# A change to a kernel

A Trainium2 kernel in raw Bass. Each change is traced through the code before it is run; then its result is given, and at the end why.

## The inputs

From the reference program:

~~~python
D_MODEL = 1024
BATCH = 1
SEQ = 256
DEPTH = 2
HEAD_DIM = 64
HEADS_A = 8
HEADS_B = 8
HEADS_C = 8
WIDTH = HEADS_A * HEAD_DIM
N_BRANCH = 3
ROPE_DIM = HEAD_DIM // 4
ROPE_THETA = 500000.0
MOBA_BLOCK = 256
MOBA_TOPK = 3
MOBA_Q_CHUNK = 32
IDX_HEADS = 8
IDX_DIM = 64
DSA_TOPK_MAX = 256
Q_BLOCK = 128
RMS_EPS = 1e-6
SECTION_SIZES = (
    WIDTH, WIDTH, WIDTH, WIDTH,
    WIDTH, WIDTH, WIDTH, WIDTH,
    WIDTH, WIDTH, WIDTH, WIDTH,
    IDX_HEADS * IDX_DIM, IDX_DIM, IDX_HEADS,
    HEADS_C,
    N_BRANCH * D_MODEL,
)
D_IN = sum(SECTION_SIZES)
SPLIT_POINTS = tuple(int(v) for v in np.cumsum(SECTION_SIZES)[:-1])
GRID_W = 64
CTX_LEN = 256
N_FOURIER_GROUPS = 4
FOURIER_GROUP_DIM = D_MODEL // 8
FOURIER_WIDTH = N_FOURIER_GROUPS * FOURIER_GROUP_DIM
N_SGU_HEADS = 4
SGU_HEAD_DIM = D_MODEL // 8
SGU_WIDTH = N_SGU_HEADS * SGU_HEAD_DIM
CHUNK = 128
EVEN_IN_WIDTH = FOURIER_WIDTH + 2 * SGU_WIDTH
EVEN_OUT_WIDTH = FOURIER_WIDTH + SGU_WIDTH
NA_HEADS = 16
def setup_inputs(seed=0):
    out = dict(first_inputs(seed))
    for name, value in second_inputs(seed + 1).items():
        if name != "x":
            out[name + "_2"] = value
    return out
def setup_inputs(seed=0):
    import zlib
    import numpy as np
    out = dict(_drawn_inputs(seed))
    spreads = {}
    factors = {'norm_gain': 3.842,
     'even_b_s_2': 3.418,
     'odd_q_g_2': 8.0,
     'odd_k_g_2': 8.0,
     'odd_rpb_2': 38.052,
     'ffn_conv_b_2': 8.0}
    for name, (base, spread) in spreads.items():
        noise = np.random.default_rng([zlib.crc32(name.encode()), seed]).standard_normal(out[name].shape)
        drawn = base * np.exp(spread * noise) if base else spread * noise
        out[name] = __import__('jax').numpy.asarray(drawn.astype(out[name].dtype))
    for name, factor in factors.items():
        out[name] = (out[name] * factor).astype(out[name].dtype)
    return out
~~~

## The kernel

This version passes the check below. Parts that the changes do not touch are left out, as marked.

~~~python
from contextlib import ExitStack
import numpy as np
import concourse.bass as bass
from concourse import mybir
F32 = mybir.dt.float32
F32R = mybir.dt.float32r
ALU = mybir.AluOpType
ACT = mybir.ActivationFunctionType
AX = mybir.AxisListType
P = 128
D = 1024
KC = D // P
SEQ = 256
CTX = 256
DEPTH = 2
# ... lines 16 to 18 left out
K_IDX0 = Q_IDX0 + 512
W_IDX0 = K_IDX0 + HD
MERGE0 = W_IDX0 + 16
D_FF = 2816
FC = D_FF // P
# ... lines 24 to 29 left out
DMA_SCRATCH = 16 * 1024
SBUF_BYTES = 224 * 1024
SLOTS = 4
UNIT = 2048
BANKS = 3
# ... lines 35 to 37 left out
AHEAD = 2
ROWS = {}
# ... lines 40 to 42 left out
    ROWS[_name] = _n
    _n += _count
VROWS = 384
# ... lines 46 to 85 left out
class Steps:
# ... lines 87 to 90 left out
        self.part = "start"
        self.layer = 0
    def step(self, *names):
        self.count[self.part] += 1
        for name in names:
            self.names[(self.part, name)] = self.count[self.part]
        return 1
# ... lines 98 to 108 left out
    def latest(self, *names):
        if self.part == "end":
            return max(self.at(x.lstrip("<"), before=x[0] == "<") for x in names)
        n = [self.known.get(("layer", x.lstrip("<")), 0) - (self.total("layer") if x[0] == "<" else 0) for x in names]
        return self.layer * self.total("layer") + (self.total("layer") + self.total("start") + max(n))
    def at(self, name, before=False):
        if before and self.part == "layer":
            return self.layer * self.total("layer") + (self.total("start") + self.known.get(("layer", name), 0))
        for part in (self.part, "layer", "start"):
            if (part, name) in self.known and not (before and part == "end"):
                return self.value(part, self.known[(part, name)])
        assert not self.known, name
        return 1
    def last(self):
        return self.value(self.part, self.count[self.part])
# ... lines 124 to 133 stand in the diff
    units += [("out", i) for i in range(4)]
    return units
BATCHES = [(x, qt, hg) for x in "iabc" for qt in range(2) for hg in range(2)]
def layer_order():
    order, ada = [], [0]
    def ada_unit(n=1):
        for _ in range(n):
            order.append(("ada", ada[0]))
# ... lines 142 to 154 stand in the diff
                order.append(("turn", k - 1, 1))
            if k < len(BATCHES):
                order.append(("scores", k))
        if n >= 5 and n % 2 == 1:
            if 4 <= k - 1 < len(BATCHES):
                order.append(("values", k - 1))
# ... lines 161 to 167 stand in the diff
            order.append(("csum",))
        if n in (3, 5):
# ... lines 170 to 175 stand in the diff
            order.append(("topk", 1, n - 11))
# ... lines 177 to 182 stand in the diff
    return order
ORDER = layer_order()
UNITS = [(kind, i) for what, *rest in ORDER if what == "unit" for kind, i in [rest]]
assert len(UNITS) % SLOTS == 0
JOBS = {}
# ... lines 188 to 196 left out
    order = [("final norm",), ("ctx",)]
# ... lines 198 to 243 left out
    for kind in ("nk", "nv"):
# ... lines 245 to 263 left out
    return 1 if kind in ("nq", "wo", "up1", "down0", "down1") else 2
END_JOBS = {}
# ... lines 266 to 270 left out
    if kind in ("f", "u", "vs", "nq", "nk", "nv"):
# ... lines 272 to 277 left out
def program(nc, ins, out, known):
    with ExitStack() as ctx:
        at = [DMA_SCRATCH]
        def sb(name, shape, dt=F32, offset=None):
            size = 4 * int(np.prod(shape[1:]))
            if offset is None:
                offset = at[0]
                at[0] += (size + 31) // 32 * 32
            return nc.alloc_sbuf_tensor_at(name, shape, dt, offset=offset)
        def bank(name, shape):
            return ctx.enter_context(nc.psum_tensor(name, shape, F32))
        def sem(name):
            return ctx.enter_context(nc.semaphore(name))
        raw = sb("raw", [P, SLOTS, UNIT])
        w_hi = sb("w_hi", [P, SLOTS, UNIT], F32R)
        w_lo = sb("w_lo", [P, SLOTS, UNIT], F32R, offset=DMA_SCRATCH)
        ada_raw = sb("ada_raw", [P, UNIT])
        ident = sb("ident", [P, P])
        ones = sb("ones", [P, P])
        vec = sb("vec", [P, VROWS])
# ... lines 298 to 300 left out
        x_t = sb("x_t", [P, KC, SEQ])
# ... lines 302 to 308 stand in the diff
        v = [sb(f"v{s}", [P, 2, WIDTH]) for s in range(2)]
# ... lines 310 to 314 left out
        turned = sb("turned", [P, 4, SEQ])
        scaled = sb("scaled", [P, 4, SEQ])
# ... lines 317 to 320 left out
        rope = sb("rope", [P, 2, SEQ])
# ... lines 322 to 328 left out
        w_small = sb("w_small", [P, KC, 80])
        w_small_lo = sb("w_small_lo", [P, KC, 80], F32R, offset=small_at)
        w_small_hi = sb("w_small_hi", [P, KC, 80], F32R)
        o_gated = sb("o_gated", [P, 2, 2, P])
# ... lines 333 to 338 stand in the diff
        add_parts = sb("add_parts", [P, 2])
        token_rstd1 = sb("token_rstd1", [P, 2])
        fbias = sb("fbias", [P, DEPTH, 8])
        fbias_now = sb("fbias_now", [P, 8])
        w_f = sb("w_f", [P, 2, 16])
# ... lines 344 to 353 left out
        at[0] = base
# ... lines 355 to 408 left out
        vec_in = qk[0][:, 0:2, :].rearrange("p a b -> p (a b)")[:, 0:VROWS].rearrange("p (a b) -> p a b", a=3)
# ... lines 410 to 412 left out
        bank_s = bank("bank_s", [P, 4, SEQ])
        bank_t = bank("bank_t", [P, 4, P])
        bank_o = bank("bank_o", [P, 512])
        bank_m = bank("bank_m", [P, 512])
        pe_steps, act_steps, dve_steps, pool_steps = (sem(f"{n}_steps") for n in ("pe", "act", "dve", "pool"))
        raw_loaded = [sem(f"raw_loaded{s}") for s in range(SLOTS)]
        ada_loaded = sem("ada_loaded")
        x_loaded = sem("x_loaded")
        consts_loaded = sem("consts_loaded")
        small_loaded = sem("small_loaded")
        stored = sem("stored")
        ctx_loaded = sem("ctx_loaded")
# ... lines 425 to 430 stand in the diff
        def enter(part, layer=0):
            for s in every:
                s.part, s.layer = part, layer
        def loaded(u, layer):
            return layer * (16 * len(UNITS) // SLOTS) + 16 * (u // SLOTS + 1)
# ... lines 436 to 438 left out
        for u, (kind, i) in enumerate(END_UNITS):
# ... lines 440 to 457 left out
        CONSTS = 6
        @block.sync
        def _(sp):
# ... lines 461 to 464 left out
            with sp.Fori(0, DEPTH) as layer:
                enter("layer", layer)
# ... lines 467 to 474 stand in the diff
                    sp.sem_inc(sp_passed, 1)
                    slot = raw[:, u % SLOTS, :]
# ... lines 477 to 481 left out
                    else:
# ... lines 483 to 488 left out
                        elif kind == "qi":
                            src = columns(Q_IDX0 + i * 256, 256)
                        else:
# ... lines 492 to 497 stand in the diff
                        sp.sem_inc(sp_passed, 1)
                        sp.dma_start(ada_raw[:, :].rearrange("p (c n) -> p c n", c=KC),
# ... lines 500 to 533 left out
        def _(pe):
# ... lines 535 to 540 stand in the diff
                        dst = [bank_s[:, 0:2, :], bank_s[:, 2:4, :], bank_o[:, :].rearrange("p (j t) -> p j t", j=2),
# ... lines 542 to 562 stand in the diff
                bank_m_read = []
                for what, *arg in ORDER:
# ... lines 565 to 575 stand in the diff
                        if kind == "out" and i == 0:
                            need.append("merged lo1")
                        for j in range(2 if kind == "branch" else 1):
# ... lines 579 to 584 left out
                            else:
                                pe.wait_ge(act_steps, act_.at(f"empty{b3}", before=k < BANKS))
# ... lines 587 to 603 stand in the diff
                                        for n, (w, a) in enumerate(((wl, ah), (wh, al), (wh, ah))):
                                            last = nc.tensor.matmul(ov[:, m, :], w[:, c, m0:m0 + P], a[:, a0 + c, :],
                                                                    start=c == 0 and n == 0,
                                                                    stop=c == kcs - 1 and n == 2)
                            last.then_inc(pe_steps, pe_.step(f"job{k}", f"unit{u}"))
# ... lines 609 to 614 stand in the diff
                        b3 = (k - BANKS) % len(JOBS)
# ... lines 616 to 626 left out
                    elif what == "ada turn":
# ... lines 628 to 654 stand in the diff
                        last.then_inc(pe_steps, pe_.step("small"))
# ... lines 656 to 661 stand in the diff
                        for t in range(2):
                            last = nc.tensor.matmul(bank_o[:, t * 16:t * 16 + 16], small_rows[:, t * P:t * P + P],
# ... lines 664 to 740 left out
            for what, *arg in END:
                if what == "unit":
# ... lines 743 to 748 left out
# ... lines 749 to 755 stand in the diff
                        a_ready = [f"h2 lo{tag} {c}" for c in range(KC)]
                    if kind == "eo":
                        ah, al = f_hi, f_lo
# ... lines 759 to 967 left out
        def _(act):
            enter("start")
            act.sem_inc(act_steps, act_.total("layer") or 1)
# ... lines 971 to 973 left out
            act.dma_start(pick[:, :], ins["pick"]).then_inc(consts_loaded, 16)
            act.dma_start(add_parts[:, :], ins["add_parts"]).then_inc(consts_loaded, 16)
# ... lines 976 to 996 stand in the diff
            act.wait_ge(dve_steps, dve_.at("s"))
            for s in range(2):
                nc.scalar.activation(s_cols[:, :, s], s_f[:, s, :], ACT.Copy, scale=0.5
                                     ).then_inc(act_steps, act_.step("s cols"))
# ... lines 1001 to 1016 stand in the diff
                            if kind == "qi":
                                dst = qk[1][:, 2 * i:2 * i + 2, :]
# ... lines 1019 to 1037 left out
                            act.wait_ge(pe_steps, pe_.at(f"job{k}"))
# ... lines 1039 to 1044 stand in the diff
                    elif what == "ada":
# ... lines 1046 to 1048 left out
                        nc.scalar.activation(ada_row[:, i % 2, :], bank_g[k % BANKS][:, 0:256], ACT.Copy
                                             ).then_inc(act_steps, act_.step(f"empty{k}", f"ada row{i}"))
                    elif what == "squares":
# ... lines 1052 to 1072 stand in the diff
                        nc.scalar.activation(small_rows, bank_m[0:80, 0:SEQ], ACT.Copy
                                             ).then_inc(act_steps, act_.step("small rows"))
# ... lines 1075 to 1129 left out
            def high(u):
                n = size(END_UNITS[u][0])
                act.wait_ge(raw_loaded[u % SLOTS], end_value[u])
                act.wait_ge(pe_steps, pe_.at(f"unit{len(UNITS) - SLOTS + u if u < SLOTS else u - SLOTS}",
                                             before=u < SLOTS))
                nc.scalar.activation(w_hi[:, u % SLOTS, 0:n], raw[:, u % SLOTS, 0:n], ACT.Copy
                                     ).then_inc(act_steps, act_.step(f"hi{u}"))
# ... lines 1137 to 1160 left out
            for what, *arg in END:
# ... lines 1162 to 1224 left out
                elif what == "squares":
# ... lines 1226 to 1235 left out
                    for s_ in range(norm_tiles(tag) // 2):
                        nc.scalar.activation(h2[:, c, s_ * SEQ:s_ * SEQ + SEQ], x_streams[s_][:, c, :], ACT.Square
                                             ).then_inc(act_steps, act_.step(f"squares{tag} {c}"))
# ... lines 1239 to 1254 stand in the diff
                            act.wait_ge(dve_steps, dve_.at(f"normed{tag} 1"))
# ... lines 1256 to 1354 left out
        def _(pool):
            enter("start")
            pool.sem_inc(pool_steps, pool_.total("layer") or 1)
            nc.gpsimd.memset(eps[:, :], EPS).then_inc(pool_steps, pool_.step("eps"))
            nc.gpsimd.memset(ones[:, :], 1.0).then_inc(pool_steps, pool_.step("ones"))
            nc.gpsimd.memset(logf[:, :, :], 0.0).then_inc(pool_steps, pool_.step("logf"))
            nc.gpsimd.memset(s_cols[:, :, :], 0.0).then_inc(pool_steps, pool_.step("s cols"))
# ... lines 1362 to 1368 stand in the diff
                    x, = arg
                    src = ki[:, :].rearrange("p (o t) -> p o t", o=1) if x == "ki" else (
# ... lines 1371 to 1373 left out
                    if x == "ki":
# ... lines 1375 to 1382 stand in the diff
            for what, *arg in END:
# ... lines 1384 to 1402 left out
        def _(dve):
            enter("start")
            dve.sem_inc(dve_steps, dve_.total("layer") or 1)
            own = lambda: dve.wait_ge(dve_steps, dve_.last())
# ... lines 1407 to 1414 stand in the diff
            add_squares(3)
# ... lines 1416 to 1421 left out
            with dve.Fori(0, DEPTH) as layer:
                enter("layer", layer)
                def low(u):
                    dve.wait_ge(act_steps, act_.at(f"hi{u}"))
                    nc.vector.tensor_tensor(w_lo[:, u % SLOTS, :], raw[:, u % SLOTS, :],
                                            w_hi[:, u % SLOTS, :].bitcast(F32), ALU.subtract
                                            ).then_inc(dve_steps, dve_.step(f"lo{u}"))
# ... lines 1429 to 1434 stand in the diff
                                      ).then_inc(dve_steps, dve_.step("fbias"))
# ... lines 1436 to 1446 left out
                for what, *arg in ORDER:
                    if what == "unit":
                        kind, i = arg
                        if pending is not None:
                            normalize(pending)
# ... lines 1452 to 1457 stand in the diff
                                continue
                            gb = bank_g[k % BANKS][:, :].rearrange("p (m t) -> p m t", m=2)
# ... lines 1460 to 1483 left out
# ... lines 1484 to 1518 stand in the diff
# ... lines 1519 to 1529 left out
                    elif what == "rope":
# ... lines 1531 to 1541 left out
                        nc.vector.stream_shuffle(turned[:, 0:n, :], buf, [(m + 8) % 16 if m < 16 else m for m in range(32)]
# ... lines 1543 to 1549 stand in the diff
                        nc.vector.tensor_tensor(buf, turned[:, 0:n, :], scaled[:, 0:n, :], ALU.add
                                                ).then_inc(dve_steps, dve_.step("rope " + x))
# ... lines 1552 to 1648 left out
            def low(u):
                n = size(END_UNITS[u][0])
                dve.wait_ge(act_steps, act_.at(f"hi{u}"))
                nc.vector.tensor_tensor(w_lo[:, u % SLOTS, 0:n], raw[:, u % SLOTS, 0:n],
                                        w_hi[:, u % SLOTS, 0:n].bitcast(F32), ALU.subtract
                                        ).then_inc(dve_steps, dve_.step(f"lo{u}"))
# ... lines 1655 to 1677 left out
            for what, *arg in END:
# ... lines 1679 to 1743 left out
                elif what in ("final norm", "mod norm"):
# ... lines 1745 to 1749 left out
                    if tag == "f":
                        dve.wait_ge(pe_steps, pe_.at("spreadf"))
                        for c in range(KC):
                            n = ROWS["final_gain"] + c
                            nc.vector.scalar_tensor_tensor(
                                x_t[:, c, :], x_t[:, c, :], vec[:, n:n + 1],
# ... lines 1756 to 1764 stand in the diff
# ... lines 1765 to 1857 left out
def kernel(**inputs):
# ... lines 1859 to 1867 left out
    rows = np.stack([rpb[:, 4 + r:8 + r, :] for r in range(4)])
# ... lines 1869 to 1871 left out
    def build(known):
        nc = bacc.Bacc("TRN2", target_bir_lowering=False, num_devices=1)
        ins = {n: nc.dram_tensor(n, a.shape, mybir.dt.from_np(a.dtype), kind="ExternalInput").ap()
# ... lines 1875 to 1882 left out
~~~

## The check

Each version is built for the chip and then run in the instruction-level simulator with its race detector on. The run must end, and the outputs must be finite and agree with the reference within bounds. A version can fail by a data race, a semaphore race, a deadlock, NaN or inf, wrong values, a read of memory that it has not written, or a refusal by the build. The simulator fills memory that was never written with NaN and refuses most reads of bytes that still belong to an earlier tile.

## Change 1, to the kernel above

~~~diff
--- before.py
+++ after.py
@@ -124,10 +124,11 @@
     def learned(self):
         return {**self.names, **self.count}
 SETS = {"a": 0, "b": 1, "c": 0}
+UNSCALED = ("qi", "qa", "ka", "va", "vb", "qb", "kb")
 def layer_units():
     units = [("qi", 0), ("qi", 1)]
-    for x in "abc":
-        units += [(s + x, i) for s in "qkvg" for i in range(2)]
+    for s in ("qa", "ka", "va", "vb", "qb", "kb", "ga", "gb", "qc", "kc", "vc", "gc"):
+        units += [(s, i) for i in range(2)]
     for n in range(3):
         for half in range(2):
             units += [("gate", n * 4 + half * 2), ("gate", n * 4 + half * 2 + 1), ("branch", n * 2 + half)]
@@ -142,13 +143,14 @@
             if ada[0]:
                 order.append(("ada turn", ada[0] - 1))
             ada[0] += 1
-    order += [("norm",)]
     for n, (kind, i) in enumerate(layer_units()):
         order.append(("unit", kind, i))
         if n % 2 == 0:
             ada_unit()
         if n == 47:
             order.append(("ada turn", ADA_UNITS - 1))
+        if n == 0:
+            order.append(("sumsq",))
         k = (n - 4) // 2
         if n >= 4 and n % 2 == 0:
             if 4 <= k - 1 < len(BATCHES) and BATCHES[k - 1][1]:
@@ -161,7 +163,7 @@
             if 4 <= k < len(BATCHES):
                 order.append(("turn", k, 0))
         if n == 1:
-            order += [("small",), ("rope", "qi")]
+            order += [("spread",), ("small",), ("rope", "qi")]
         if n == 2:
             order += [("small turn",), ("rope", "ki")]
         if n == 3:
@@ -170,6 +172,8 @@
             order.append(("rope", {3: "qa", 5: "ka"}[n]))
         if n in (11, 13):
             order.append(("rope", {11: "qb", 13: "kb"}[n]))
+        if n in (9, 10):
+            order.append(("h", n - 9))
         if 6 <= n <= 9:
             order.append(("topk", 0, n - 6))
         if 11 <= n <= 14:
@@ -177,6 +181,7 @@
         if n == 43:
             order.append(("merged",))
         if n >= 44:
+            order.append(("x gain", n - 44))
             order.append(("squares", n - 44))
             order.append(("sums", n - 44))
     assert ada[0] == ADA_UNITS
@@ -302,7 +307,10 @@
         base = at[0]
         h_hi = sb("h_hi", [P, KC, SEQ], F32R)
         h_lo = sb("h_lo", [P, KC, SEQ], F32R)
+        o_hi_at = at[0]
         o_hi = sb("o_hi", [P, 12, SEQ], F32R)
+        rope_r = sb("rope_r", [P, 2, SEQ], offset=o_hi_at + 8192)
+        rstd_b = sb("rstd_b", [P, SEQ], offset=o_hi_at + 10240)
         o_lo = sb("o_lo", [P, 12, SEQ], F32R)
         h = sb("h", [P, KC, SEQ])
         qk = [sb(f"qk{s}", [P, 8, SEQ]) for s in range(2)]
@@ -333,6 +341,7 @@
         branch_y = turned[:, 0:2, :]
         pick = sb("pick", [P, 8])
         gain = sb("gain", [P, KC])
+        gain_next = sb("gain_next", [P, KC])
         ada_bias = sb("ada_bias", [P, 48])
         mod_now = sb("mod_now", [P, 48, 2])
         ada_row = sb("ada_row", [P, 2, 256])
@@ -425,6 +434,7 @@
         end_loaded = sem("end_loaded")
         odd_loaded = sem("odd_loaded")
         bias_loaded = [sem(f"bias_loaded{n}") for n in range(3)]
+        x_gained, x_squared, first_lo = sem("x_gained"), sem("x_squared"), sem("first_lo")
         sp_passed, dve_passed, pe_passed = sem("sp_passed"), sem("dve_passed"), sem("pe_passed")
         pe_, act_, dve_, pool_ = (Steps(known.get(n)) for n in ("pe", "act", "dve", "pool"))
         every = (pe_, act_, dve_, pool_)
@@ -467,8 +477,6 @@
                 w_in_l = ins["w_in"][bass.ds(layer, 1)].rearrange("l (c p) n -> (l p) c n", p=P)
                 def columns(c0, n):
                     return w_in_l[:, :, c0:c0 + n]
-                sp.wait_ge(pe_steps, pe_.at("small", before=True))
-                sp.dma_start(w_small[:, :, :], columns(K_IDX0, 80)).then_inc(small_loaded, 16)
                 for u, (kind, i) in enumerate(UNITS):
                     before = (u - SLOTS) % len(UNITS)
                     sp.wait_ge(pe_steps, pe_.at(f"unit{before}", before=u < SLOTS))
@@ -492,6 +500,9 @@
                             section = "abc".index(kind[1]) * 4 + "qkvg".index(kind[0])
                             src = columns(section * WIDTH + i * 256, 256)
                     sp.dma_start(dst, src).then_inc(raw_loaded[u % SLOTS], 16)
+                    if u == 1:
+                        sp.wait_ge(pe_steps, pe_.at("small", before=True))
+                        sp.dma_start(w_small[:, :, :], columns(K_IDX0, 80)).then_inc(small_loaded, 16)
                     if u and u % 2 == 0 or u == len(UNITS) - 1:
                         n = u // 2 if u % 2 else u // 2 - 1
                         sp.wait_ge(pe_steps, pe_.at(f"ada{(n - 1) % ADA_UNITS}", before=n == 0))
@@ -535,6 +546,9 @@
             enter("start")
             pe.sem_inc(pe_steps, pe_.total("layer") or 1)
             pe.wait_ge(x_loaded, 16 * 3)
+            for a in range(3):
+                last = nc.tensor.transpose(bank_t[:, a, :], vec_in[:, a, :], ident[:, :])
+            last.then_inc(pe_steps, pe_.step("vec turned"))
             for b in range(4):
                 for j in range(2):
                     for t in range(2):
@@ -542,21 +556,14 @@
                                bank_m[:, :].rearrange("p (j t) -> p j t", j=2)][b][:, j, t * P:t * P + P]
                         last = nc.tensor.transpose(dst, x_in[:, t, (2 * b + j) * P:(2 * b + j + 1) * P], ident[:, :])
                 last.then_inc(pe_steps, pe_.step(f"x turned{b}"))
-            for a in range(3):
-                last = nc.tensor.transpose(bank_t[:, a, :], vec_in[:, a, :], ident[:, :])
-            last.then_inc(pe_steps, pe_.step("vec turned"))
-            def sum_squares():
-                pe.wait_ge(dve_steps, dve_.at("added3", before=True) if pe_.part == "layer" else dve_.at("added3"))
+            def sum_squares(layer=None):
+                pe.wait_ge(x_squared, layer + 1 if pe_.part == "layer" else DEPTH + 1)
                 for t in range(2):
                     for j in range(2):
                         last = nc.tensor.matmul(bank_m[:, SUM_COL + t:SUM_COL + t + 1],
-                                                qk[1][:, j, t * P:t * P + P], ones[:, 0:1],
+                                                qk[0][:, j, t * P:t * P + P], ones[:, 0:1],
                                                 start=j == 0, stop=j == 1)
                 last.then_inc(pe_steps, pe_.step("sumsq"))
-            pe.wait_ge(consts_loaded, 16 * CONSTS)
-            pe.wait_ge(pool_steps, pool_.at("ones"))
-            pe.wait_ge(act_steps, act_.at("s cols"))
-            pe.wait_ge(dve_steps, dve_.at("added3"))
             with pe.Fori(0, DEPTH) as layer:
                 enter("layer", layer)
                 u = 0
@@ -565,11 +572,14 @@
                     if what == "unit":
                         kind, i = arg
                         s = u % SLOTS
-                        need = [f"lo{u}"]
+                        need = [f"lo{u}"] if u >= AHEAD else []
+                        if u < AHEAD:
+                            pe.wait_ge(first_lo, layer * AHEAD + (u + 1))
                         kcs = 4 if kind == "branch" else KC
                         wh = w_hi[:, s, :].rearrange("p (c n) -> p c n", c=kcs)
                         wl = w_lo[:, s, :].rearrange("p (c n) -> p c n", c=kcs)
-                        if kind in ("qi", "qa") and i == 0:
+                        hh, hl = (o_hi, o_lo) if kind in UNSCALED else (h_hi, h_lo)
+                        if kind == "ga" and i == 0:
                             need.append("h lo1")
                         if kind == "branch" and i % 2 == 0:
                             need.append(f"o lo{7 + 4 * (i // 2)}")
@@ -587,17 +597,26 @@
                             if need:
                                 pe.wait_ge(dve_steps, dve_.latest(*need))
                             need = []
-                            if kind[0] == "v":
+                            if u == 0:
+                                ov = gb[:, :].rearrange("p (m t) -> p m t", m=2)
+                                for c in range(KC):
+                                    pe.wait_ge(x_gained, layer * KC + (c + 1))
+                                    for m in range(2):
+                                        for n, (w, a) in enumerate(((wl, hh), (wh, hl), (wh, hh))):
+                                            last = nc.tensor.matmul(ov[:, m, :], w[:, c, m * P:m * P + P], a[:, c, :],
+                                                                    start=(m, c, n) == (0, 0, 0),
+                                                                    stop=(m, c, n) == (1, KC - 1, 2))
+                            elif kind[0] == "v":
                                 ov = gb[:, :].rearrange("p (t n) -> p t n", t=2)
                                 for t in range(2):
                                     for c in range(KC):
-                                        for n, (a, w) in enumerate(((h_lo, wh), (h_hi, wl), (h_hi, wh))):
+                                        for n, (a, w) in enumerate(((hl, wh), (hh, wl), (hh, wh))):
                                             last = nc.tensor.matmul(ov[:, t, :], a[:, c, t * P:t * P + P], w[:, c, :],
                                                                     start=c == 0 and n == 0,
                                                                     stop=c == KC - 1 and n == 2)
                             else:
                                 ov = gb[:, :].rearrange("p (m t) -> p m t", m=2)
-                                ah, al, a0 = (o_hi, o_lo, 4 * (i // 2)) if kind == "branch" else (h_hi, h_lo, 0)
+                                ah, al, a0 = (o_hi, o_lo, 4 * (i // 2)) if kind == "branch" else (hh, hl, 0)
                                 for m in range(2):
                                     m0 = j * 256 + m * P
                                     for c in range(kcs):
@@ -609,6 +628,8 @@
                         u += 1
                     elif what == "ada":
                         i, = arg
+                        if i == 0:
+                            pe.wait_ge(act_steps, act_.at("s cols"))
                         pe.wait_ge(ada_loaded, layer * (16 * ADA_UNITS) + 16 * (i + 1))
                         pe.sem_inc(pe_passed, 1)
                         k = JOBS[("ada", i, 0)]
@@ -628,27 +649,30 @@
                         i, = arg
                         pe.wait_ge(act_steps, act_.latest(f"ada row{i}", *bank_m_read))
                         if i == 0:
+                            pe.wait_ge(consts_loaded, 16 * CONSTS)
                             pe.wait_ge(dve_steps, dve_.at("mod now", before=True))
                         for m in range(2):
                             n = ADA_COL + 4 * i + 2 * m
                             last = nc.tensor.matmul(bank_m[:, n:n + 2], ada_row[:, i % 2, m * P:m * P + P],
                                                     add_parts[:, :], start=True, stop=True)
                         last.then_inc(pe_steps, pe_.step(f"ada turn{i}"))
-                    elif what == "norm":
-                        sum_squares()
+                    elif what == "sumsq":
+                        pe.wait_ge(pool_steps, pool_.at("ones"))
+                        sum_squares(layer)
+                        bank_m_read = ["root"]
+                    elif what == "spread":
                         pe.wait_ge(dve_steps, dve_.at("token rstd"))
                         for t in range(2):
                             last = nc.tensor.matmul(bank_o[:, t * P:t * P + P],
                                                     token_rstd1[:, t:t + 1].to_broadcast([P, P]), ident[:, :],
                                                     start=True, stop=True)
                         last.then_inc(pe_steps, pe_.step("spread"))
-                        bank_m_read = ["root"]
                     elif what == "small":
                         pe.wait_ge(act_steps, act_.at("root"))
                         pe.wait_ge(dve_steps, dve_.at("small lo"))
                         n = 0
                         for c in range(KC):
-                            for w, a in ((w_small_lo, h_hi), (w_small_hi, h_lo), (w_small_hi, h_hi)):
+                            for w, a in ((w_small_lo, o_hi), (w_small_hi, o_lo), (w_small_hi, o_hi)):
                                 last = nc.tensor.matmul(bank_m[0:80, 0:SEQ], w[:, c, :], a[:, c, :],
                                                         start=n == 0, stop=n == 3 * KC - 1)
                                 n += 1
@@ -656,6 +680,7 @@
                         bank_m_read = ["small rows"]
                     elif what == "small turn":
                         pe.wait_ge(act_steps, act_.at("small rows"))
+                        pe.wait_ge(dve_steps, dve_.at("rope r"))
                         for e in range(2):
                             nc.tensor.matmul(bank_m[64 * e:64 * e + 64, 0:SEQ], ident[0:80, 0:64], small_rows,
                                              start=True, stop=True)
@@ -749,7 +774,10 @@
                     wide = P if down else 256
                     wh = w_hi[:, st, 0:kcs * wide].rearrange("p (c n) -> p c n", c=kcs)
                     wl = w_lo[:, st, 0:kcs * wide].rearrange("p (c n) -> p c n", c=kcs)
-                    pe.wait_ge(dve_steps, dve_.at(f"lo{u}"))
+                    if u < AHEAD:
+                        pe.wait_ge(first_lo, DEPTH * AHEAD + (u + 1))
+                    else:
+                        pe.wait_ge(dve_steps, dve_.at(f"lo{u}"))
                     ah, al, a_ready = h2_hi, h2_lo, None
                     if i == 0 and kind in ("vs", "nq", "up0", "up1"):
                         tag = {"vs": "00", "nq": "10", "up0": "01", "up1": "11"}[kind]
@@ -976,21 +1004,29 @@
             act.dma_start(fbias[:, :, :].rearrange("p l h -> p (l h)"),
                          ins["forget_bias"].rearrange("(o l) h -> o (l h)", o=1).to_broadcast([P, DEPTH * 8])
                          ).then_inc(consts_loaded, 16)
-            for b in range(4):
-                act.wait_ge(pe_steps, pe_.at(f"x turned{b}"))
-                src = [bank_s[:, 0:2, :], bank_s[:, 2:4, :], bank_o[:, :].rearrange("p (j t) -> p j t", j=2),
-                       bank_m[:, :].rearrange("p (j t) -> p j t", j=2)][b]
-                nc.scalar.activation(x_t[:, 2 * b:2 * b + 2, :], src, ACT.Copy).then_inc(act_steps, act_.step("x"))
-            act.wait_ge(act_steps, act_.last())
+            x_banks = [bank_s[:, 0:2, :], bank_s[:, 2:4, :], bank_o[:, :].rearrange("p (j t) -> p j t", j=2),
+                       bank_m[:, :].rearrange("p (j t) -> p j t", j=2)]
             def squares(i):
-                nc.scalar.activation(qk[1][:, 2 * i:2 * i + 2, :], x_t[:, 2 * i:2 * i + 2, :], ACT.Square
+                nc.scalar.activation(qk[0][:, 2 * i:2 * i + 2, :], x_t[:, 2 * i:2 * i + 2, :], ACT.Square
                                      ).then_inc(act_steps, act_.step(f"squares{i}"))
-            for i in range(4):
-                squares(i)
             act.wait_ge(pe_steps, pe_.at("vec turned"))
             nc.scalar.activation(vec[:, :].rearrange("p (a b) -> p a b", a=3), bank_t[:, 0:3, :], ACT.Copy
                                  ).then_inc(act_steps, act_.step("vec"))
             act.wait_ge(act_steps, act_.last())
+            for b in range(4):
+                act.wait_ge(pe_steps, pe_.at(f"x turned{b}"))
+                for j in range(2):
+                    c = 2 * b + j
+                    n = ROWS["norm_gain"] + c
+                    nc.scalar.activation(o_hi[:, c, :], x_banks[b][:, j, :], ACT.Copy, scale=vec[:, n:n + 1]
+                                         ).then_inc(act_steps, act_.step(f"x hi{c}"))
+                if b % 2 == 0:
+                    act.wait_ge(raw_loaded[b // 2], 16)
+                    nc.scalar.activation(w_hi[:, b // 2, :], raw[:, b // 2, :], ACT.Copy
+                                         ).then_inc(act_steps, act_.step(f"hi{b // 2}"))
+            for i in range(4):
+                act.wait_ge(dve_steps, dve_.at(f"x{i}"))
+                squares(i)
             cc = vec[:, ROWS["c"]:ROWS["c"] + 16].rearrange("p (s c) -> p s c", s=2)
             nc.scalar.activation(s_f[:, :, :], cc, ACT.Tanh, scale=0.5).then_inc(act_steps, act_.step("s tanh"))
             act.wait_ge(pool_steps, pool_.at("s cols"))
@@ -1001,16 +1037,18 @@
             with act.Fori(0, DEPTH) as layer:
                 enter("layer", layer)
                 def high(u):
-                    act.wait_ge(raw_loaded[u % SLOTS], loaded(u, layer))
-                    act.wait_ge(pe_steps, pe_.at(f"unit{(u - SLOTS) % len(UNITS)}", before=u < SLOTS))
+                    if u < AHEAD:
+                        act.wait_ge(raw_loaded[u % SLOTS], loaded(u, layer + 1))
+                    else:
+                        act.wait_ge(raw_loaded[u % SLOTS], loaded(u, layer))
+                    act.wait_ge(pe_steps, pe_.at(f"unit{(u - SLOTS) % len(UNITS)}", before=AHEAD <= u < SLOTS))
                     nc.scalar.activation(w_hi[:, u % SLOTS, :], raw[:, u % SLOTS, :], ACT.Copy
                                          ).then_inc(act_steps, act_.step(f"hi{u}"))
                 u = 0
                 for what, *arg in ORDER:
                     if what == "unit":
                         kind, i = arg
-                        if u + AHEAD < len(UNITS):
-                            high(u + AHEAD)
+                        high((u + AHEAD) % len(UNITS))
                         for j in range(2 if kind == "branch" else 1):
                             k = JOBS[(kind, i, j)]
                             gb = bank_g[k % BANKS][:, :].rearrange("p (m t) -> p m t", m=2)
@@ -1039,6 +1077,13 @@
                             if kind[0] == "g":
                                 nc.scalar.activation(dst, gb, ACT.Tanh, scale=0.5).then_inc(
                                     act_steps, act_.step(f"tanh{k}", f"empty{k}"))
+                            elif kind in UNSCALED and kind[0] == "v":
+                                if kind == "va" and i == 0:
+                                    act.wait_ge(dve_steps, dve_.at("token rstd"))
+                                for t in range(2):
+                                    nc.scalar.activation(dst[:, t, :], gb[:, t, :], ACT.Copy,
+                                                         scale=token_rstd1[:, t:t + 1]
+                                                         ).then_inc(act_steps, act_.step(f"empty{k}"))
                             else:
                                 nc.scalar.activation(dst, gb, ACT.Copy).then_inc(act_steps, act_.step(f"empty{k}"))
                         u += 1
@@ -1052,21 +1097,30 @@
                         i, = arg
                         act.wait_ge(dve_steps, dve_.at(f"empty{JOBS[('out', i, 0)]}"))
                         squares(i)
-                    elif what == "norm":
-                        high(0)
+                    elif what == "x gain":
+                        i, = arg
+                        act.wait_ge(dve_steps, dve_.at(f"empty{JOBS[('out', i, 0)]}"))
+                        for c in (2 * i, 2 * i + 1):
+                            nc.scalar.activation(o_hi[:, c, :], x_t[:, c, :], ACT.Copy, scale=gain_next[:, c:c + 1]
+                                                 ).then_inc(act_steps, act_.step(f"x hi{c}"))
+                    elif what == "sumsq":
                         act.wait_ge(pe_steps, pe_.at("sumsq"))
                         nc.scalar.activation(token_root1[:, :], bank_m[:, SUM_COL:SUM_COL + 2], ACT.Sqrt,
                                              scale=1.0 / D, bias=eps[:, 0:1]).then_inc(act_steps, act_.step("root"))
-                        high(1)
                         act.wait_ge(small_loaded, layer * 16 + 16)
                         act.wait_ge(pe_steps, pe_.at("small", before=True))
                         nc.scalar.activation(w_small_hi[:, :, :], w_small[:, :, :], ACT.Copy
                                              ).then_inc(act_steps, act_.step("small hi"))
-                        for half in range(2):
-                            c = slice(4 * half, 4 * half + 4)
-                            act.wait_ge(dve_steps, dve_.at(f"h{4 * half + 3}"))
-                            nc.scalar.activation(h_hi[:, c, :], h[:, c, :], ACT.Copy
-                                                 ).then_inc(act_steps, act_.step(f"h hi{half}"))
+                    elif what == "spread":
+                        act.wait_ge(pe_steps, pe_.at("spread"))
+                        nc.scalar.activation(rstd_b[:, :], bank_o[:, 0:SEQ], ACT.Copy
+                                             ).then_inc(act_steps, act_.step("rstd b"))
+                    elif what == "h":
+                        half, = arg
+                        c = slice(4 * half, 4 * half + 4)
+                        act.wait_ge(dve_steps, dve_.at(f"h{4 * half + 3}"))
+                        nc.scalar.activation(h_hi[:, c, :], h[:, c, :], ACT.Copy
+                                             ).then_inc(act_steps, act_.step(f"h hi{half}"))
                     elif what == "small":
                         act.wait_ge(pe_steps, pe_.at("small"))
                         act.wait_ge(dve_steps, dve_.at("picked", before=True))
@@ -1239,16 +1293,12 @@
                 elif what in ("final norm", "mod norm"):
                     tag = "f" if what == "final norm" else f"{arg[0]}{arg[1]}"
                     tiles = norm_tiles(tag)
-                    if tag == "00":
-                        high(0)
                     col = SUM_COL if tag == "f" else 0
                     act.wait_ge(pe_steps, pe_.at("sumsq" if tag == "f" else f"sumsq{tag}"))
                     nc.scalar.activation(token_root[:, 0:tiles], bank_m[:, col:col + tiles], ACT.Sqrt, scale=1.0 / D,
                                          bias=eps[:, 0:1]).then_inc(act_steps, act_.step(f"root{tag}"))
                     if tag == "f":
                         continue
-                    if tag == "00":
-                        high(1)
                     ly, w = arg
                     for c in range(KC):
                         if c == 1:
@@ -1362,7 +1412,7 @@
             pool.wait_ge(consts_loaded, 16 * CONSTS)
             with pool.Fori(0, DEPTH) as layer:
                 enter("layer", layer)
-                before = "rope kb"
+                before = "rope r"
                 for what, *arg in ORDER:
                     if what != "rope":
                         continue
@@ -1375,8 +1425,8 @@
                         pool.wait_ge(act_steps, act_.at("ki"))
                     else:
                         pool.wait_ge(act_steps, act_.at(f"empty{JOBS[(x, 1, 0)]}"))
-                    pool.wait_ge(dve_steps, dve_.at(before, before=x == "qi"))
-                    nc.gpsimd.tensor_tensor(scaled[:, 0:n, :], src, rope[:, 0:1, :].to_broadcast([P, n, SEQ]), ALU.mult
+                    pool.wait_ge(dve_steps, dve_.at(before))
+                    nc.gpsimd.tensor_tensor(scaled[:, 0:n, :], src, rope_r[:, 0:1, :].to_broadcast([P, n, SEQ]), ALU.mult
                                             ).then_inc(pool_steps, pool_.step("cos " + x))
                     before = "rope " + x
             enter("end")
@@ -1407,8 +1457,32 @@
             plain = lambda: dve.sem_inc(dve_passed, 1)
             def add_squares(i):
                 own()
-                nc.vector.tensor_tensor(qk[1][:, 0:2, :], qk[1][:, 0:2, :], qk[1][:, 2 * i:2 * i + 2, :], ALU.add
-                                        ).then_inc(dve_steps, dve_.step(f"added{i}"))
+                to = qk[0][:, 0:2, :]
+                if i < 3:
+                    nc.vector.tensor_tensor(to, to, qk[0][:, 2 * i:2 * i + 2, :], ALU.add
+                                            ).then_inc(dve_steps, dve_.step(f"added{i}"))
+                else:
+                    nc.vector.tensor_tensor(to, to, qk[0][:, 6:8, :], ALU.add).then_inc(x_squared, 1)
+            def x_low(c, gains):
+                dve.wait_ge(act_steps, act_.at(f"x hi{c}"))
+                nc.vector.scalar_tensor_tensor(o_lo[:, c, :], x_t[:, c, :], gains[:, c:c + 1],
+                                               o_hi[:, c, :].bitcast(F32), ALU.mult, ALU.subtract
+                                               ).then_inc(x_gained, 1)
+            def first_low(u):
+                dve.wait_ge(act_steps, act_.at(f"hi{u}"))
+                nc.vector.tensor_tensor(w_lo[:, u % SLOTS, :], raw[:, u % SLOTS, :],
+                                        w_hi[:, u % SLOTS, :].bitcast(F32), ALU.subtract).then_inc(first_lo, 1)
+            x_banks = [bank_s[:, 0:2, :], bank_s[:, 2:4, :], bank_o[:, :].rearrange("p (j t) -> p j t", j=2),
+                       bank_m[:, :].rearrange("p (j t) -> p j t", j=2)]
+            n = ROWS["norm_gain"]
+            for b in range(4):
+                dve.wait_ge(act_steps, act_.at(f"x hi{2 * b + 1}"))
+                nc.vector.tensor_copy(x_t[:, 2 * b:2 * b + 2, :], x_banks[b]).then_inc(dve_steps, dve_.step(f"x{b}"))
+                own()
+                for c in (2 * b, 2 * b + 1):
+                    x_low(c, vec[:, n:n + KC])
+                if b % 2 == 0:
+                    first_low(b // 2)
             dve.wait_ge(act_steps, act_.at("squares3"))
             add_squares(1)
             add_squares(2)
@@ -1429,6 +1503,8 @@
                 own()
                 nc.vector.tensor_copy(gain[:, :], vec[:, bass.ds(layer * KC + ROWS["norm_gain"], KC)]
                                       ).then_inc(dve_steps, dve_.step("gain"))
+                nc.vector.tensor_copy(gain_next[:, :], vec[:, bass.ds(layer * KC + (ROWS["norm_gain"] + KC), KC)]
+                                      ).then_inc(dve_steps, dve_.step("gain next"))
                 nc.vector.tensor_copy(ada_bias[:, :], vec[:, bass.ds(layer * 48 + ROWS["ada_b"], 48)]
                                       ).then_inc(dve_steps, dve_.step("ada bias"))
                 nc.vector.tensor_copy(fbias_now[:, :], fbias[:, bass.ds(layer, 1), :]
@@ -1452,6 +1528,8 @@
                             pending = None
                         if u + AHEAD < len(UNITS):
                             low(u + AHEAD)
+                        else:
+                            first_low(u + AHEAD - len(UNITS))
                         for j in range(2 if kind == "branch" else 1):
                             k = JOBS[(kind, i, j)]
                             if evacuator(kind) != "dve":
@@ -1484,35 +1562,45 @@
                     elif what == "sums" and arg[0]:
                         dve.wait_ge(act_steps, act_.at(f"squares{arg[0]}"))
                         add_squares(arg[0])
-                    elif what == "norm":
-                        low(0)
+                    elif what == "x gain":
+                        own()
+                        for c in (2 * arg[0], 2 * arg[0] + 1):
+                            x_low(c, gain_next)
+                    elif what == "sumsq":
                         dve.wait_ge(act_steps, act_.at("root"))
                         nc.vector.reciprocal(token_rstd1[:, :], token_root1[:, :]).then_inc(
                             dve_steps, dve_.step("token rstd"))
-                        dve.wait_ge(pe_steps, pe_.at("spread"))
-                        own()
-                        for c in range(KC):
-                            nc.vector.scalar_tensor_tensor(h[:, c, :], x_t[:, c, :], gain[:, c:c + 1],
-                                                           bank_o[:, 0:SEQ], ALU.mult, ALU.mult).then_inc(
-                                dve_steps, dve_.step(f"h{c}"))
-                        own()
-                        for half in range(2):
-                            c = slice(4 * half, 4 * half + 4)
-                            dve.wait_ge(act_steps, act_.at(f"h hi{half}"))
-                            nc.vector.tensor_tensor(h_lo[:, c, :], h[:, c, :], h_hi[:, c, :].bitcast(F32), ALU.subtract
-                                                    ).then_inc(dve_steps, dve_.step(f"h lo{half}"))
-                        low(1)
                         dve.wait_ge(act_steps, act_.at("small hi"))
                         nc.vector.tensor_tensor(w_small_lo[:, :, :], w_small[:, :, :], w_small_hi[:, :, :].bitcast(F32),
                                                 ALU.subtract).then_inc(dve_steps, dve_.step("small lo"))
+                    elif what == "spread":
+                        dve.wait_ge(pe_steps, pe_.at("spread"))
+                        nc.vector.tensor_tensor(rope_r[:, :, :], rope[:, :, :],
+                                                bank_o[:, 0:SEQ].rearrange("p (o t) -> p o t", o=1).to_broadcast([P, 2, SEQ]),
+                                                ALU.mult).then_inc(dve_steps, dve_.step("rope r"))
+                    elif what == "h":
+                        half, = arg
+                        dve.wait_ge(act_steps, act_.at("rstd b"))
+                        own()
+                        for c in range(4 * half, 4 * half + 4):
+                            nc.vector.scalar_tensor_tensor(h[:, c, :], x_t[:, c, :], gain[:, c:c + 1],
+                                                           rstd_b[:, :], ALU.mult, ALU.mult).then_inc(
+                                dve_steps, dve_.step(f"h{c}"))
+                        c = slice(4 * half, 4 * half + 4)
+                        own()
+                        dve.wait_ge(act_steps, act_.at(f"h hi{half}"))
+                        nc.vector.tensor_tensor(h_lo[:, c, :], h[:, c, :], h_hi[:, c, :].bitcast(F32), ALU.subtract
+                                                ).then_inc(dve_steps, dve_.step(f"h lo{half}"))
                     elif what == "small turn":
                         dve.wait_ge(pe_steps, pe_.at("small turn"))
                         wf = bank_o[:, 0:32].rearrange("p (t n) -> p t n", t=2)
-                        nc.vector.tensor_scalar(w_f[:, :, 0:8], wf[:, :, 0:8], 8 ** -0.5 * 64 ** -0.5, None, ALU.mult
-                                                ).then_inc(dve_steps, dve_.step("w idx"))
-                        nc.vector.tensor_tensor(w_f[:, :, 8:16], wf[:, :, 8:16],
-                                                fbias_now[:, :].rearrange("p (o n) -> p o n", o=1).to_broadcast(
-                                                    [P, 2, 8]), ALU.add).then_inc(dve_steps, dve_.step("f"))
+                        for t in range(2):
+                            nc.vector.tensor_scalar(w_f[:, t, 0:8], wf[:, t, 0:8], token_rstd1[:, t:t + 1],
+                                                    8 ** -0.5 * 64 ** -0.5, ALU.mult, ALU.mult
+                                                    ).then_inc(dve_steps, dve_.step("w idx"))
+                            nc.vector.scalar_tensor_tensor(w_f[:, t, 8:16], wf[:, t, 8:16], token_rstd1[:, t:t + 1],
+                                                           fbias_now[:, :], ALU.mult, ALU.add).then_inc(
+                                dve_steps, dve_.step("f"))
                         own()
                         nc.vector.tensor_scalar(f_min[:, :, :], w_f[:, :, 8:16], -1.0, None, ALU.mult
                                                 ).then_inc(dve_steps, dve_.step("f neg"))
@@ -1543,7 +1631,7 @@
                                                  ).then_inc(dve_steps, dve_.step("swap"))
                         own()
                         nc.vector.tensor_tensor(turned[:, 0:n, :], turned[:, 0:n, :],
-                                                rope[:, 1:2, :].to_broadcast([P, n, SEQ]), ALU.mult
+                                                rope_r[:, 1:2, :].to_broadcast([P, n, SEQ]), ALU.mult
                                                 ).then_inc(dve_steps, dve_.step("sin"))
                         dve.wait_ge(pool_steps, pool_.at("cos " + x))
                         own()
@@ -1756,9 +1844,6 @@
                                 bank_m[:, 0:SEQ], ALU.mult, ALU.mult
                             ).then_inc(dve_steps, dve_.step(f"x normed{c}"))
                         continue
-                    if tag == "00":
-                        for n in range(AHEAD):
-                            low(n)
                     dve.wait_ge(pe_steps, pe_.at(f"spread{tag}"))
                     for c in range(2):
                         for s_ in range(tiles // 2):
~~~

### Trace

1. Hunks in order.
   - `UNSCALED` is added. Units are reordered: `va,vb` at n=6..9, `qb,kb` at 10..13, `ga` at 14,15.
   - `norm` splits into `sumsq` (n=0), `spread` (n=1) and `h` (n=9,10). `x gain` is added at n=44..47.
   - `rope_r` and `rstd_b` overlay `o_hi`. `gain_next` and the semaphores `x_gained`, `x_squared`, `first_lo` are new.
   - SP moves the `w_small` load after u=1.
   - PE: vec transposes go first, start waits are moved, squares are read from `qk[0]`, unit 0 runs chunk by chunk, and unscaled units read `o_hi/o_lo`.
   - ACT: scaled x copies, `hi0/hi1` one layer early, scaled v evacuation, `rstd b`. The end-part `high(0/1)` is gone.
   - Pool and DVE use `rope_r`. DVE gets `x_low`, `first_low`, `rope r`, and `w_f` scaled by `token_rstd1`.

2. Overlay bytes. `o_hi` is 12×1024 = 12288 bytes. Chunks 0..7 end at 8192, `rope_r` takes 8192..10240 and `rstd_b` 10240..11264. Unscaled matmuls read `a[:, c, :]` with c<8, so the overlays are clear of them. Chunks 8..11 belong to branch c, whose batches are k=12..15, so scores start at n=28. The last `rope_r` read is `rope kb` at n=13 and the last `rstd_b` read is `h` at n=10. In layer 1 both writes wait for `spread`, which PE issues after layer 0's branch matmuls. It closes.

3. When do attention outputs overwrite chunks 0..3 while x is still needed? `values` at n=15 has k=5 and handles batch 4, the first a batch. The last unscaled unit is kb at n=13. PE completes matmuls in program order, so a write following a values matmul is late enough.

4. `first_lo`. Start adds 2 and each layer adds 2 at n=46,47. PE waits for layer 0: 1, 2; layer 1: 3, 4; end: 5, 6 (`DEPTH * AHEAD + u + 1`). Total 6, exact. `x_gained`: 8 from start, waits 1..8 in layer 0 and 9..16 in layer 1, final 24. `x_squared`: 1 from start, waits 1, 2, and 3 at the end.

5. Early weights. At n=46 ACT runs `high(0)` and waits `loaded(0, layer+1)`: 192+16=208 in layer 0, 400 in layer 1. SP issues layer 1's u=0 load after PE unit44, already ahead of unit 46. ACT also waits unit44 with `before` false, then unit45 for slot 1. In layer 1 the load is end unit 0, whose SP lines are partly left out; the printed lines show no cycle. In start, ACT waits `raw_loaded[0]` and `[1]` at 16; SP reaches u=0 and u=1 without the `small` wait now in front. `small` comes after u=1, and PE start needs only `x_loaded`. No cycle.

6. Unit 0 accumulation. `start=(m, c, n) == (0, 0, 0)` occurs once for both column halves of one 2 KiB bank. As the Trainium skill's PSUM page states, that start clears the bits of the whole bank, so m=1's first matmul overwrites and later ones add. A start per half would have erased bits between the interleaved groups. This form is right.

7. Start buffers. `vec_in` lies in `qk[0][:, 0:2]`, and squares now write there; ACT first waits `vec turned`, so the read is over. `o_hi` chunks are written after `x turned{b}`, while PE may still read `x_in`; where `x_in` lies is left out. `x_t` is written by DVE after `x hi`, `own()` precedes `x_low`, and ACT waits `x{i}` before squaring. Eps is covered by ACT's `s cols` wait on Pool.

8. Squares at n≥44 use `qk[0]`. Branch c's last scores are at n=34 and ACT waits for the `out` evacuation, so this closes. Sumsq is read before `qa` evacuates into `qk[0]`, because ACT waits `sumsq` first.

9. Values. Every q and k passes through rope with `rope_r`, cos and sin both times rstd, so the sum carries rstd once. v is token-major, scaled by `token_rstd1[:, t:t+1]`. `w_f` multiplies both column groups by rstd before the forget bias. Gates and c read `h_hi/h_lo` after `h lo1`. The arithmetic matches the normalized product.

10. `spread` readers. ACT waits `spread` and reads `bank_o[:, 0:SEQ]` into `rstd_b`; DVE waits `spread` and reads the same columns for `rope_r`. Nothing orders the two reads. The PSUM page says read against read by two engines in one bank and quadrant collides on the chip. As data, two reads do not conflict; whether the race detector counts them is not shown. The next write, `small turn`, waits `small rows` (after `rstd b` on ACT) and `rope r`, so both reads precede it. This remains the main doubt.

11. `gain_next` in layer 1 takes 8 columns past norm_gain's 16 inside `vec` (384). The products go to `o_hi/o_lo` with no later unit reading them as x. The end part overlays this region from `base`; its first writers and their waits are left out. DVE rewriting `gain_next` follows its own earlier reads: the `own()` before the `gain` copy waits for the previous layer's last step, which DVE issues after them.

12. `h` is now written at n=9,10. ACT's `h_hi` write follows `spread`, after the previous layer's `out` reads. Whether another tile shares `h` at that time is in omitted lines. `w_small_lo` over `w_small` is still guarded by `small`.

13. Weighing: counts, bank bits, overlays and scaling all close. The riskiest new accesses are the paired `bank_o` reads; the `small turn` waits on `rope r` and `small rows` protect their data, though not against a read-read bank conflict. The forecast is that the version passes, with a race as the leading alternative.

Verdict before the run: it passes the check (chance of passing: 66 in 100).

### Result

The version failed with a data race.

~~~text
PsumBankConflict: PSUM bank conflict (core 0): Activation READ(bank_o) and the earlier DVE READ(bank_o) both use PSUM bank 6, partitions 0-31, and nothing orders them: the earlier instruction is DVE instruction #27 and engine Activation is only synchronized with DVE instructions through #24.
Prior Instruction I-12521 : DVE TensorTensor wait:S[pe_steps]>=R[DVE_tmp_12518] out=[dt.float32@rope_r_63_set:[[512, 128], [1, 512]]] in=[dt.float32@rope_81_set:[[512, 128], [1, 512]], dt.float32@bank_o_set:[[512, 128], [0, 2], [1, 256]]] op=AluOpType.mult  update:S[dve_steps]++1
Current Instruction I-10378 : ACT Activation wait:S[pe_steps]>=R[Activation_tmp_10375] out=[dt.float32@rstd_b_64_set:[[256, 128], [1, 256]]] in=[dt.float32@bank_o_set:[[512, 128], [1, 256]], 0, 1, 0] func=ActivationFunctionType.Copy  update:S[act_steps]++1
~~~

## Trying a fix

Step 10 found this fault: its unordered pair on `bank_o` is the message's Activation read into `rstd_b` and DVE instruction #27 writing `rope_r`, in bank 6. ACT is synchronized with DVE only through #24. ACT must wait for `rope r` before it reads.

~~~diff
--- before.py
+++ after.py
@@ -1114,4 +1114,5 @@
                     elif what == "spread":
                         act.wait_ge(pe_steps, pe_.at("spread"))
+                        act.wait_ge(dve_steps, dve_.at("rope r"))
                         nc.scalar.activation(rstd_b[:, :], bank_o[:, 0:SEQ], ACT.Copy
                                              ).then_inc(act_steps, act_.step("rstd b"))
~~~

The added wait puts ACT's read after DVE's completed read, and `small turn` still follows both. No step count or space changes. In the layer before `rope r`, the printed DVE waits need only earlier ACT work (`hi2`, `root`, `small hi`, `hi3`) and PE's `spread`, so no cycle appears. The main risk is a second fault hidden so far, likely where the end part reuses the buffers of `qk[0]` or `o_hi` under left-out waits. Chance of passing: 68 in 100.

The patched version passed the check.

The run confirms that one wait, ACT on `rope r`, cures the fault; the patched version was not run on a chip. The bank needs the two reads ordered, in either order; "ACT must wait" is too narrow, and the patch puts DVE first. ACT and its later work now wait for DVE's multiply, and ACT's own `spread` wait becomes redundant. The feared second fault in the end part rested on left-out lines, and the run did not show it.

## Why change 1 failed

The deciding rule is the Trainium skill's PSUM page: accesses by two engines to one bank and quadrant at once collide, reads against reads included. Before the change DVE alone read the `spread` result, in the `norm` multiply, so its wait on the matmul was enough. A chip is exposed too: the page measured ScalarE-read with VectorE-read raising `PSUM_COLLISION` and mostly returning wrong data where they overlap.

The trace in hindsight. Step 10 found the pair, wrote "Nothing orders the two reads", and cited the rule that reads collide. It went wrong in leaving that as a doubt: "As data, two reads do not conflict". The PSUM page counts such reads as a collision, so the missing wait should have set the forecast.

Step 13 then weighed the waits of `small turn`, which order only later writes, and forecast a pass.

Step 7 checked the start buffers without this rule. There too ACT and DVE both read `x_banks[b]`, and `dve.wait_ge(act_steps, act_.at(f"x hi{2 * b + 1}"))` orders the two reads. The `spread` branch had no such line until the patched version gave ACT one.

Step 9 is too wide in "Every q and k passes through rope". The printed `rope` entries are `qi`, `ki`, `qa`, `ka`, `qb` and `kb`; `qc` and `kc` are not among them and get their rstd through `h`.

To carry over. When a change makes a second engine read a PSUM result, look for a wait between the two readers as well as one from the matmul; two unordered reads of one bank and quadrant by ACT and DVE are a fault by themselves.
